# A change to a kernel

A Trainium2 kernel in raw Bass. Each change is traced through the code before it is run; then its result is given, and at the end why.

## The inputs

From the reference program:

~~~python
D_MODEL = 2048
BATCH = 1
SEQ = 256
DEPTH = 1
GRID_W = 64
CTX_LEN = 256
N_MIXERS = 2
S5_GROUP = 16
S5_GROUPS = D_MODEL // S5_GROUP
S5_STATE = 64
S5_DT_MIN = 0.001
S5_DT_MAX = 0.1
HG_HEADS = 16
HG_DK = D_MODEL // HG_HEADS
HG_DV = D_MODEL // HG_HEADS
HG_CHUNK = 32
MLP_HIDDEN = 4 * D_MODEL
NORM_EPS = 1e-6
DEPTH_2 = 2
CONV_DIM = D_MODEL // 2
CONV_GROUPS = 8
CONV_GROUP_DIM = CONV_DIM // CONV_GROUPS
CONV_WIDTH = 31
CONV_PAD = (CONV_WIDTH - 1) // 2
SGU_DIM = D_MODEL // 2
SGU_HEADS = 8
SGU_HEAD_DIM = SGU_DIM // SGU_HEADS
CHUNK = 128
IN_DIM = 2 * CONV_DIM + 2 * SGU_DIM
MIX_DIM = CONV_DIM + SGU_DIM
FNET_GROUPS = 8
FNET_GROUP_DIM = D_MODEL // FNET_GROUPS
D_FF = ((8 * D_MODEL + 3 * 256 - 1) // (3 * 256)) * 256
N_EVEN = (DEPTH_2 + 1) // 2
N_ODD = DEPTH_2 // 2
RMS_EPS = 1e-6
LN_EPS = 1e-5
_first_inputs = second_inputs
_narrow_inputs = second_inputs
_drawn_inputs = setup_inputs
def setup_inputs(seed=0):
    out = dict(first_inputs(seed))
    for name, value in second_inputs(seed + 1).items():
        if name != "x":
            out[name + "_2"] = value
    return out
def setup_inputs(seed=0):
    import zlib
    import numpy as np
    out = dict(_drawn_inputs(seed))
    spreads = {}
    factors = {}
    for name, (base, spread) in spreads.items():
        noise = np.random.default_rng([zlib.crc32(name.encode()), seed]).standard_normal(out[name].shape)
        drawn = base * np.exp(spread * noise) if base else spread * noise
        out[name] = __import__('jax').numpy.asarray(drawn.astype(out[name].dtype))
    for name, factor in factors.items():
        out[name] = (out[name] * factor).astype(out[name].dtype)
    return out
~~~

## The kernel

This version passes the check below. Parts that the changes do not touch are left out, as marked.

~~~python
from contextlib import ExitStack
import numpy as np
import concourse.bass as bass
from concourse import mybir
F32 = mybir.dt.float32
F32R = mybir.dt.float32r
I32 = mybir.dt.int32
ALU = mybir.AluOpType
ACT = mybir.ActivationFunctionType
AX = mybir.AxisListType
P = 128
D = 2048
KT = D // P
TOK = 256
# ... lines 15 to 21 left out
UK, UN = 4, 512
SLOTS = 4
NT = UN // P
# ... lines 25 to 57 left out
    def __init__(self, eng, sem, base=0):
        self.eng, self.sem, self.n, self.base = eng, sem, 0, base
# ... lines 60 to 64 left out
def two_layer_kernel(nc, a, out):
    ctx = ExitStack()
    with ctx:
# ... lines 68 to 83 left out
        xin = whole("xin", [P, KT, 2 * TOK], F32R)
# ... lines 85 to 160 left out
        w_hi = gm("w_hi", [P, SLOTS, UK * UN], F32R)
        w_lo = gm("w_lo", [P, SLOTS, UK * UN], F32R)
        hid_at = gm.at
        hid = gm("hid", [P, KT, 2 * TOK], F32R)
        y_at = gm.at
        y = gm("y", [P, KT, TOK])
        xr = gm("xr", [P, KT, TOK])
        tmp = gm("tmp", [P, 2, NT, TOK])
# ... lines 169 to 188 left out
        dft_c = dft[:, 0:4 * HALF].rearrange("p (a b) -> p a b", a=4)
        dft_t = dft[:, 4 * HALF:4 * HALF + 2 * TOK].rearrange("p (a b) -> p a b", a=2)
        dft_sign = dft[:, 4 * HALF + 2 * TOK:4 * HALF + 2 * TOK + 1]
# ... lines 192 to 197 stand in the diff
        w_mod = a["w_mod"][0].rearrange("(k p) n -> p k n", p=P)
        c_view = [a["s5_c_re"][0].rearrange("d (k g) h p -> k (g h) d p", g=GT),
                  a["s5_c_im"][0].rearrange("d (k g) h p -> k (g h) d p", g=GT)]
# ... lines 201 to 211 left out
        for v in par_src:
            n, done = v.shape[0], 0
# ... lines 214 to 245 left out
        FF = a["ffn_w_gate_2"].shape[2]
        FULL = FF // (KT * P)
        REST = FF % (KT * P) // UN
        MLP_PARTS = a["w_mlp_in"].shape[2] // (KT * P)
# ... lines 250 to 256 left out
        GLU, MLP = (0, 0), (32, 8)
        AB_IN = (MLP[0] + 32 * MLP_PARTS, MLP[1] + 8 * MLP_PARTS)
        AB_OUT = (AB_IN[0] + 32, AB_IN[1] + 8)
        FFN0 = (AB_OUT[0] + 16, AB_OUT[1] + 4)
        FFN_UNITS, FFN_BLOCKS = 48 * FULL + 8 * REST + 4 * REST, 12 * FULL + 2 * REST + 4
        FNET = (FFN0[0] + FFN_UNITS, FFN0[1] + FFN_BLOCKS)
# ... lines 263 to 285 stand in the diff
            def __init__(self, n, block, post, gain, shift, sq, to_xin):
                self.n, self.block, self.post, self.gain, self.shift = n, block, post, gain, shift
                self.sq, self.to_xin = sq, to_xin
                self.xn = NCK * [0, 1, 3, 5].index(n)
                self.x0 = X_SEAM.get(n)
        def pcol(name, off=0):
            return lambda k: par[:, cols[name] + off + k:cols[name] + off + k + 1]
        SEAMS = [
            Seam(0, MLP[1], lambda k: coef[:, k:k + 1], lambda k: coef[:, KT + k:KT + k + 1],
# ... lines 295 to 299 left out
        SEAMS = {s.n: s for s in SEAMS}
        RAW_GAIN = {2: pcol("ffn_g"), 4: pcol("ffn_g", KT)}
        def GEMM_SP(sp):
            def unit(u, slot, src, k, col, early=None):
                if early is not None and early < SLOTS:
                    sp.wait_ge(ada_unit, ADA_UNITS - SLOTS + early + 1)
                else:
                    sp.wait_ge(lo_ready, u - (SLOTS - 1))
                sp.dma_start(raw[:, slot, :, :], src[:, ds(k * UK, UK), ds(col, UN)]).then_inc(raw_ready[slot], 16)
# ... lines 309 to 333 left out
            sp.wait_ge(conv_in_ready, 1)
            sp.wait_ge(conv_in2_ready, 1)
# ... lines 336 to 339 left out
            def ffn(l, base):
                with sp.Fori(0, FULL) as q:
                    with sp.Fori(0, 4) as i:
                        block_(48 * q + (8 * i + base), w_gate[l], q * (4 * UN) + i * UN)
                        block_(48 * q + (8 * i + (base + 4)), w_up[l], q * (4 * UN) + i * UN)
                    with sp.Fori(0, 4) as i:
                        block_(48 * q + (4 * i + (base + 32)), w_down[l], i * UN, q * 4)
                b2 = base + 48 * FULL
                with sp.Fori(0, REST) as i:
                    block_(8 * i + b2, w_gate[l], i * UN + FULL * 4 * UN)
                    block_(8 * i + (b2 + 4), w_up[l], i * UN + FULL * 4 * UN)
                b3 = b2 + 8 * REST
                for v in range(4 * REST):
# ... lines 353 to 359 stand in the diff
            ffn(1, FFN1[0])
            for t in range(4):
                dh, th = divmod(t, 2)
# ... lines 363 to 366 left out
        def GEMM_PE(pe):
            def block_(u, blk, half, operand, ready=None, units=4, slot0=0, between=None):
                if not isinstance(blk, int):
                    pe.wait_ge(folded, blk + (-1))
                elif blk > 1:
                    pe.wait_ge(folded, blk - 1)
                for k in range(units):
                    slot = (slot0 + k) % SLOTS
                    if ready is not None:
                        ready(k)
                    pe.wait_ge(lo_ready, u + (k + 1))
# ... lines 378 to 387 stand in the diff
            def xin_from(base):
                return lambda k: pe.wait_ge(xin_ready, base + k + 1)
            def hid_from(part):
                return lambda k: pe.wait_ge(hid_ready, part + (k + 2))
            def seam(s):
                pe.wait_ge(folded, s.block - 1)
                if s.post:
                    for c in range(NCK):
                        pe.wait_ge(y_sq, NCK * s.n + c + 1)
# ... lines 397 to 399 left out
                for c in range(NCK):
                    pe.wait_ge(x_sq, NCK * s.n + c + 1)
# ... lines 402 to 404 left out
            def mixer():
                pe.wait_ge(folded, AB_OUT[1])
# ... lines 407 to 409 left out
                ins.then_inc(ws_tr, 1)
                pe.wait_ge(conv_dve, (8 - CONV_POOL) * W_CONV)
                pe.wait_ge(conv_pool, CONV_POOL * W_CONV)
# ... lines 413 to 419 stand in the diff
                pe.wait_ge(conv_sqd, 1)
                for k in range(8):
                    ins = pe.matmul(ps[k // 2][:, k % 2 * TOK:(k % 2 + 1) * TOK], ones, conv_sq[:, k, :], start=True, stop=True)
                ins.then_inc(conv_var, 1)
                pe.wait_ge(v_sqd, 1)
                for k in range(8):
                    ins = pe.matmul(ps[7][:, 0:TOK], ones, tmp[:, k // 4, k % 4, :], start=(k == 0), stop=(k == 7))
                ins.then_inc(v_var, 1)
                pe.wait_ge(v_out, 1)
                pe.wait_ge(conv_ms, 1)
# ... lines 430 to 432 left out
                ins.then_inc(v_tr, 1)
# ... lines 434 to 474 left out
            def ffn(base, n, hid0):
                u0, b0 = base
                def sum_of_squares():
                    pe.wait_ge(x_red, n)
                    for part in range(2):
                        ins = pe.matmul(ps[4][:, 0:TOK], ones, conv_tmp[:, part, :], start=(part == 0), stop=(part == 1))
                    ins.then_inc(x_sum, 1)
                def gate_up(u, blk):
                    block_(u, blk, 0, hid)
                    block_(u + 4, blk + 1, 1, hid)
                def down(q):
                    with pe.Fori(0, 2) as i:
                        for j in range(2):
                            block_(48 * q + (8 * i + (u0 + 32 + 4 * j)), 12 * q + (2 * i + (b0 + 8 + j)), j, xin,
                                   hid_from(4 * q + hid0))
                block_(u0, b0, 0, hid, xin_from(X_SEAM[n]), between=sum_of_squares)
                pe.wait_ge(x_ms, n + 1)
                block_(u0 + 4, b0 + 1, 1, hid)
                with pe.Fori(1, 4) as i:
                    gate_up(8 * i + u0, 2 * i + b0)
                down(0)
                with pe.Fori(1, FULL) as q:
                    with pe.Fori(0, 4) as i:
                        gate_up(48 * q + (8 * i + u0), 12 * q + (2 * i + b0))
                    down(q)
                u1, b1 = u0 + 48 * FULL, b0 + 12 * FULL
                with pe.Fori(0, REST) as i:
                    gate_up(8 * i + u1, 2 * i + b1)
                u2, b2 = u1 + 8 * REST, b1 + 2 * REST
                for c in range(4):
                    block_(u2 + REST * c, b2 + c, c % 2, xin, hid_from(hid0 + 4 * FULL), REST, REST * c % SLOTS)
# ... lines 506 to 548 left out
            for t in range(4):
                dh, th = divmod(t, 2)
                for k in range(8):
                    pe.wait_ge(xn_ready, SEAMS[5].xn + 2 * dh + k // 4 + 1)
                    ins = pe.transpose(ps[2 * t + k // 4][:, k % 4 * P:(k % 4 + 1) * P], hf[:, 8 * dh + k, th * P:(th + 1) * P], ident)
                ins.then_inc(final_tr, 1)
        def first_high_parts(act, slots):
            for slot in slots:
                act.wait_ge(raw_ready[slot], 16 * (ADA_UNITS // SLOTS + 1))
                act.activation(w_hi[:, slot, :], raw[:, slot, :, :].rearrange("p k n -> p (k n)"), ACT.Copy).then_inc(hi_ready, 1)
        def first_low_parts(dve, slots):
            for slot in slots:
                dve.wait_ge(hi_ready, slot + 1)
                dve.tensor_tensor(w_lo[:, slot, :], raw[:, slot, :, :].rearrange("p k n -> p (k n)"),
                                  w_hi[:, slot, :].bitcast(F32), ALU.subtract).then_inc(lo_ready, 1)
        def GEMM_ACT(act):
            def split_unit(u, slot, dma, early=False):
                act.wait_ge(raw_ready[slot], dma)
                if not early:
                    act.wait_ge(pe_unit, u - (SLOTS - 1))
                act.activation(w_hi[:, slot, :], raw[:, slot, :, :].rearrange("p k n -> p (k n)"), ACT.Copy).then_inc(hi_ready, 1)
            ADA_DMA = ADA_UNITS // SLOTS
            def split(grp, early=False, slots=range(SLOTS)):
                for slot in slots:
                    split_unit(4 * grp + slot, slot, 16 * grp + 16 * (ADA_DMA + 1), early)
# ... lines 574 to 580 stand in the diff
                for c in range(0 if s.to_xin else REST, NCK):
                    square_x(s, c)
                act.wait_ge(x_ms, s.n + 1)
                act.activation(rs[:, 1, :], rs[:, 1, :], ACT.Sqrt).then_inc(x_root, 1)
                if s.to_xin:
                    for c in range(NCK):
                        act.wait_ge(xn_ready, s.xn + c + 1)
                        if s.shift:
                            for k in range(CH * c, CH * (c + 1)):
                                ins = act.activation(hf[:, k, :], hf[:, k, :], ACT.Identity, bias=s.shift(k))
# ... lines 591 to 630 stand in the diff
                    square_x(s, c)
                if s.n != 5:
                    split(g2 + REST, slots=(0, 1))
                square_x(s, REST - 1)
                if s.n != 5:
                    split(g2 + REST, slots=(2, 3))
            def copy_x(b):
                act.wait_ge(x_rows_tr, b + 1)
                act.activation(xr[:, 8 * b:8 * b + 8, :].rearrange("p k t -> p (k t)"),
                               acc[:, 4 * (1 - b):4 * (1 - b) + 4, :].rearrange("p b n -> p (b n)"), ACT.Copy).then_inc(x_turned, 1)
            act.wait_ge(z_lo, KT)
            act.wait_ge(ada_done, 1)
            for i in range(4):
                for g in (2 * i + 1, 2 * i + 2):
# ... lines 645 to 678 stand in the diff
            act.activation(conv_sq[:, :, :], z[:, 0:8, :], ACT.Square).then_inc(conv_sqd, 1)
            act.wait_ge(v_centred, 1)
            act.activation(tmp[:, :, :, :].rearrange("p a b t -> p (a b) t"), z[:, 24:32, :], ACT.Square).then_inc(v_sqd, 1)
            act.wait_ge(v_ms, 1)
            act.activation(rs[:, 0, :], rs[:, 0, :], ACT.Sqrt).then_inc(v_root, 1)
            act.wait_ge(conv_ms, 1)
            act.activation(conv_sq[:, :, :], conv_sq[:, :, :], ACT.Sqrt).then_inc(conv_root, 1)
            act.wait_ge(v_tr, 1)
            act.activation(vt[:, :, :, :].rearrange("p n h c -> p (n h c)"), acc[:, 0:4, :].rearrange("p b n -> p (b n)"), ACT.Copy).then_inc(v_sb, 1)
            act.wait_ge(conv_normed, 1)
            for c in range(2):
                for k in range(CH * c, CH * (c + 1)):
                    ins = act.activation(z[:, k, :], z[:, k, :], ACT.Silu, bias=par[:, cols["cln_b"] + k:cols["cln_b"] + k + 1],
                                         scale=par[:, cols["cln_g"] + k:cols["cln_g"] + k + 1])
                ins.then_inc(conv_out, 1)
            for c in range(2):
                act.wait_ge(conv_out, c + 1)
                act.activation(xin[:, CH * c:CH * (c + 1), 0:TOK], z[:, CH * c:CH * (c + 1), :], ACT.Copy).then_inc(xin_hi, 1)
# ... lines 697 to 704 stand in the diff
                    act.wait_ge(f1_done, g + 1)
                    if g >= 2:
                        act.wait_ge(f2_done, g - 1)
                    src, dst = ps[2 * (g % 2)], tmp[:, g % 2, 0:2, :]
                    act.activation(dst[:, :, 0:HALF], src.rearrange("p (a t) -> p a t", a=2)[:, :, 0:HALF], ACT.Copy)
                    act.activation(dst[:, 0, HALF:TOK], src[:, P - 1:0:-1], ACT.Copy)
                    act.activation(dst[:, 1, HALF:TOK], src[:, TOK + P - 1:TOK:-1], ACT.Identity, scale=dft_sign).then_inc(f1_sb, 1)
# ... lines 712 to 719 stand in the diff
                act.activation(out_rows[:, t, :], acc[:, 2 * t:2 * t + 2, :].rearrange("p b n -> p (b n)"), ACT.Copy).then_inc(final_sb, 1)
        def GEMM_DVE(dve):
            MUL, ADD, SUB = ALU.mult, ALU.add, ALU.subtract
            def split(grp, slots=range(SLOTS)):
                for slot in slots:
# ... lines 725 to 734 stand in the diff
                return dve.tensor_tensor(dst[:, k, TOK:2 * TOK], src, dst[:, k, 0:TOK].bitcast(F32), SUB).then_inc(done, 1)
            def rsqrt(n, src, part, ms, root, done, width, eps):
                dve.tensor_scalar(rs[:, part, :], src, 1.0 / width, eps, MUL, ADD).then_inc(ms, 1)
                dve.wait_ge(root, n)
                dve.reciprocal(rs[:, part, :], rs[:, part, :]).then_inc(done, 1)
                dve.wait_ge(done, n)
            def seam(s):
                n = s.n
                if s.post:
                    dve.wait_ge(y_sum, n + 1)
                    rsqrt(n + 1, ps[0][:, 0:TOK], 0, y_ms, y_root, y_rs, D, EPS)
                    for c in range(NCK):
# ... lines 747 to 749 left out
                        dve.wait_ge(y_normed, NCK * n + c + 1)
                        dve.tensor_tensor(xr[:, chunk(c), :], xr[:, chunk(c), :], y[:, chunk(c), :], ADD).then_inc(x_new, 1)
                dve.wait_ge(x_sum, n + 1)
                rsqrt(n + 1, ps[1][:, 0:TOK], 1, x_ms, x_root, x_rs, D, EPS)
                for c in range(NCK + 1):
                    if c < NCK:
                        for k in range(CH * c, CH * (c + 1)):
                            ins = dve.scalar_tensor_tensor(hf[:, k, :], xr[:, k, :], s.gain(k), rs[:, 1, :], MUL, MUL)
                        ins.then_inc(xn_ready, 1)
# ... lines 759 to 761 left out
            def fourier(s):
# ... lines 763 to 765 left out
                def even_odd(c):
                    for k in range(CH * c, CH * (c + 1)):
                        ins = dve.scalar_tensor_tensor(hf[:, k, :], xr[:, k, :], s.gain(k), rs[:, 1, :], MUL, MUL)
                    ins.then_inc(xn_ready, 1)
                    dve.wait_ge(xn_ready, SEAMS[3].xn + c + 1)
                    low, high = hf[:, chunk(c), 1:P], hf[:, chunk(c), TOK - 1:P:-1]
                    dve.tensor_tensor(odd[:, chunk(c), 1:P], low, high, SUB).then_inc(f_odd, 1)
# ... lines 773 to 777 left out
                for g in range(8):
                    dve.wait_ge(f_hi, g + 1)
                    rest(xin, ps[4 + g % 2].rearrange("p (k t) -> p k t", k=2), slice(2 * g, 2 * g + 2), f_lo)
                    if g == 0:
                        even_odd(3)
            def hidden(n, c, half, dst):
                dve.wait_ge(hid_hi, n + 1)
                rest(dst, tmp[:, half], chunk(c), hid_ready)
            def join_raw(n, units, blk, bias):
# ... lines 787 to 801 stand in the diff
                    for k in range(CH * c, CH * (c + 1)):
                        ins = dve.scalar_tensor_tensor(hid[:, k, TOK:2 * TOK], xr[:, k, :], gain(k), hid[:, k, 0:TOK].bitcast(F32), MUL, SUB)
                    ins.then_inc(xin_ready, 1)
                    if c >= NCK - 2:
                        part = slice(0, CH * (NCK - 1)) if c == NCK - 2 else chunk(c)
                        dve.wait_ge(x_sq, NCK * n + c + 1)
# ... lines 808 to 852 stand in the diff
                    upto = REST * (c + 2) if c < 3 else REST * 4
                    for v in range(ahead, min(upto, REST * 4)):
                        split(g2 + v // SLOTS, [v % SLOTS])
# ... lines 856 to 864 stand in the diff
            dve.tensor_tensor(coef[:, 0:KT], ada[:, 0:KT], par[:, cols["mix_post"]:cols["mix_post"] + KT], MUL).then_inc(y_added, 1)
            dve.tensor_tensor(coef[:, 2 * KT:3 * KT], ada[:, 3 * KT:4 * KT], par[:, cols["mlp_post"]:cols["mlp_post"] + KT], MUL).then_inc(hid_ready, 1)
            dve.scalar_tensor_tensor(coef[:, KT:2 * KT], ada[:, 2 * KT:3 * KT], 1.0, par[:, cols["mlp_pre"]:cols["mlp_pre"] + KT],
                                     ADD, MUL).then_inc(coef_ready, 1)
            with dve.Fori(0, 4) as i:
                split(2 * i + 1)
# ... lines 871 to 878 stand in the diff
            seam(SEAMS[0])
            G = MLP[0] // 4
            with dve.Fori(0, MLP_PARTS) as q:
                with dve.Fori(0, 2) as i:
# ... lines 883 to 900 stand in the diff
                if first == 0:
                    for k in tiles:
                        dve.tensor_scalar(z[:, k, :], conv_in[:, k, 0:TOK], par[:, cols["dw_w"] + k:cols["dw_w"] + k + 1],
                                          par[:, cols["dw_b"] + k:cols["dw_b"] + k + 1], MUL, ADD).then_inc(conv_dve, 1)
                    first = 1
                before = (4 - CONV_POOL) * W_CONV if tiles[0] > CONV_POOL else 0
                with dve.Fori(first, last) as w:
                    for n, k in enumerate(tiles):
                        x, c = conv_in[:, k, ds(w, TOK)], par[:, ds(8 * w + (cols["dw_w"] + k), 1)]
                        dve.wait_ge(conv_dve, len(tiles) * w + (before + n + 1 - len(tiles)))
# ... lines 911 to 919 stand in the diff
                    convolve(first_half, 0, 16)
# ... lines 921 to 927 stand in the diff
                    convolve(second_half, 7 * (j - 4), min(7 * (j - 3), 26))
            convolve(second_half, 26, W_CONV)
            zc, zu, zv = z[:, 0:8, :], z[:, 16:24, :], z[:, 24:32, :]
            flat = "p k t -> p (k t)"
            lower = acc[:, 0:4, :].rearrange("p b n -> p (b n)")
            def wide(v):
                return v.unsqueeze(1).broadcast_to([P, 8, TOK])
            dve.wait_ge(conv_mean, 1)
            dve.scalar_tensor_tensor(zc.rearrange(flat), lower, -1.0 / P, zc.rearrange(flat), MUL, ADD).then_inc(conv_centred, 1)
            dve.wait_ge(v_mean, 1)
            dve.tensor_scalar(rs[:, 1, :], ps[4][:, 0:TOK], 1.0 / (8 * P), None, MUL).then_inc(v_mu, 1)
            dve.wait_ge(v_mu, 1)
            dve.tensor_tensor(zv, zv, wide(rs[:, 1, :]), SUB).then_inc(v_centred, 1)
            dve.wait_ge(conv_var, 1)
            dve.tensor_scalar(conv_sq[:, :, :].rearrange(flat), lower, 1.0 / P, LN_EPS, MUL, ADD).then_inc(conv_ms, 1)
            dve.wait_ge(v_var, 1)
            rsqrt(1, ps[7][:, 0:TOK], 0, v_ms, v_root, v_rs, 8 * P, LN_EPS)
            dve.tensor_tensor(zv, zv, wide(rs[:, 0, :]), MUL).then_inc(v_scaled, 1)
            dve.wait_ge(v_scaled, 1)
# ... lines 947 to 949 left out
            ins.then_inc(v_out, 1)
            dve.wait_ge(conv_root, 1)
            dve.reciprocal(conv_sq[:, :, :], conv_sq[:, :, :]).then_inc(conv_rs, 1)
            dve.wait_ge(conv_rs, 1)
            dve.tensor_tensor(zc, zc, conv_sq[:, :, :], MUL).then_inc(conv_normed, 1)
            for c in range(2):
                dve.wait_ge(mixed, c + 1)
                dve.tensor_tensor(z[:, 16 + CH * c:16 + CH * (c + 1), :].rearrange(flat), z[:, 16 + CH * c:16 + CH * (c + 1), :].rearrange(flat),
                                  acc[:, 4 + 2 * c:6 + 2 * c, :].rearrange("p b n -> p (b n)"), MUL).then_inc(gated, 1)
            for c in range(4):
# ... lines 960 to 970 stand in the diff
            pool.wait_ge(x_new, NCK)
            pool.memset(yflat, 0.0).then_inc(y_zero, 1)
# ... lines 973 to 979 stand in the diff
            step = 0
            for w in range(W_CONV):
                for k in range(CONV_POOL):
                    x, c = conv_in[:, k, w:w + TOK], par[:, cols["dw_w"] + 8 * w + k:cols["dw_w"] + 8 * w + k + 1]
                    if w == 0:
                        pool.tensor_scalar(z[:, k, :], x, c, par[:, cols["dw_b"] + k:cols["dw_b"] + k + 1],
                                           ALU.mult, ALU.add).then_inc(conv_pool, 1)
                    else:
                        pool.wait_ge(conv_pool, step - 1)
                        pool.tensor_scalar(conv_tmp[:, step % 2, :], x, c, None, ALU.mult).then_inc(conv_mul, 1)
# ... lines 990 to 998 stand in the diff
        BLOCK_COL = {MOD[b][v]: (1 - v) * D + b * UN for b in range(4) for v in range(2)}
        BLOCK_COL.update({m: 2 * D + n * UN for n, m in enumerate(ADA)})
        def ada_units(queue, m, units=range(UK)):
            col = BLOCK_COL[m]
            for k in units:
                if m:
                    queue.wait_ge(ada_unit, 4 * m + (k - 3))
                queue.dma_start(raw[:, k, :, :], w_mod[:, k * UK:(k + 1) * UK, col:col + UN]).then_inc(raw_ready[k], 16)
        @block.sync
        def _(sp):
# ... lines 1009 to 1017 left out
            def load_xs(half):
                for s in range(2):
                    sp.dma_start(xs[s * NCH:(s + 1) * NCH, :, :], xch[s][:, 4 * half:4 * half + 4, :]).then_inc(xs_in, 16)
# ... lines 1021 to 1064 left out
        def _(pe):
# ... lines 1066 to 1077 left out
            def select_b(n):
                ri, d = n % 2, n // 2
                for h in range(GRP):
                    bank = ps[3 + 2 * (n % 2) + h // 8]
# ... lines 1082 to 1772 left out
~~~

## The check

Each version is built for the chip and then run in the instruction-level simulator with its race detector on. The run must end, and the outputs must be finite and agree with the reference within bounds. A version can fail by a data race, a semaphore race, a deadlock, NaN or inf, wrong values, a read of memory that it has not written, or a refusal by the build. The simulator fills memory that was never written with NaN and refuses most reads of bytes that still belong to an earlier tile.

## Change 1, to the kernel above

~~~diff
--- before.py
+++ after.py
@@ -192,6 +192,7 @@
         odd = Region(hid_at + 16 * KB, hid_at + 24 * KB)("odd", [P, KT, P])
         acc = ctx.enter_context(nc.psum_tensor("acc", [P, 8, 512], F32))
         ps = [acc[:, i, :] for i in range(8)]
+        sums = [acc[:, 4 * h:4 * h + 4, 0:TOK] for h in range(2)]
         r_dram = nc.dram_tensor("r_scratch", [2, GT, GRP, 15 * GRP], F32, kind="Internal").ap()
         x2, ctx2 = a["x"][0], a["ctx"][0]
         xch = [ctx2.rearrange("(c j) d -> c j d", j=L), x2.rearrange("(c j) d -> c j d", j=L)]
@@ -263,23 +264,21 @@
         FFN1 = (FNET[0] + 16, FNET[1] + 4)
         UNITS, BLOCKS = FFN1[0] + FFN_UNITS, FFN1[1] + FFN_BLOCKS
         HID0, HID1 = 4 * MLP_PARTS, 4 * MLP_PARTS + 4 * FULL + REST
-        Y_MLP, Y_FFN0 = 1 + 4, 1 + 4 + 4 * MLP_PARTS
-        Y_FFN1 = Y_FFN0 + 4 * (FULL + 1)
         CH = 4
         NCK = KT // CH
         X_SEAM = {0: 0, 1: NCK, 2: 3 * NCK, 4: 4 * NCK}
         X_MIX = 2 * NCK
-        (hi_ready, lo_ready, pe_unit, x_turned, folded, gate_act, h_ready, hid_hi, hid_ready, y_added, y_zero, x_rows_in,
+        (hi_ready, lo_ready, pe_unit, x_turned, folded, gate_act, relu_done, hid_hi, hid_ready, y_added, y_zero, x_rows_in,
          x_rows_tr, coef_ready, xin_hi, xin_ready, y_sq, y_sum, y_ms, y_root, y_rs, y_normed, x_new, x_sq, x_sum,
-         x_ms, x_root, x_rs, xn_ready, xn_shifted, gate_sig, pad_zero, conv_in_ready, conv_in2_ready, conv_dve,
+         x_ms, x_root, x_rs, xn_ready, xn_shifted, pad_zero, conv_in_ready, conv_in2_ready, conv_dve,
          conv_pool, conv_mul, conv_mean, conv_centred, conv_sqd, conv_var, conv_ms, conv_root, conv_rs, conv_normed,
-         conv_out, u_gelu, v_gelu, v_mean, v_mu, v_centred, v_sqd, v_var, v_ms, v_root, v_rs, v_scaled, v_out, v_tr,
+         conv_out, v_mean, v_mu, v_centred, v_sqd, v_var, v_ms, v_root, v_rs, v_scaled, v_out, v_tr,
          v_sb, sgu_in, ws_tr, ws_sb, mixed, gated, dft_in, f1_done, f1_sb, f2_done, f_hi, f_lo, f_odd, f_even, final_tr, final_sb,
          x_red, scaled, out_done) = (sem(n) for n in """
-            hi_ready lo_ready pe_unit x_turned folded gate_act h_ready hid_hi hid_ready y_added y_zero x_rows_in x_rows_tr
+            hi_ready lo_ready pe_unit x_turned folded gate_act relu_done hid_hi hid_ready y_added y_zero x_rows_in x_rows_tr
             coef_ready xin_hi xin_ready y_sq y_sum y_ms y_root y_rs y_normed x_new x_sq x_sum x_ms x_root x_rs
-            xn_ready xn_shifted gate_sig pad_zero conv_in_ready conv_in2_ready conv_dve conv_pool conv_mul conv_mean
-            conv_centred conv_sqd conv_var conv_ms conv_root conv_rs conv_normed conv_out u_gelu v_gelu v_mean v_mu
+            xn_ready xn_shifted pad_zero conv_in_ready conv_in2_ready conv_dve conv_pool conv_mul conv_mean
+            conv_centred conv_sqd conv_var conv_ms conv_root conv_rs conv_normed conv_out v_mean v_mu
             v_centred v_sqd v_var v_ms v_root v_rs v_scaled v_out v_tr v_sb sgu_in ws_tr ws_sb mixed gated dft_in
             f1_done f1_sb f2_done f_hi f_lo f_odd f_even final_tr final_sb x_red scaled out_done""".split())
         class Seam:
@@ -353,7 +352,7 @@
                     unit(b3 + v, v % SLOTS, w_down[l], 4 * FULL + v % REST, v // REST * UN)
             ffn(0, FFN0[0])
             block_(FNET[0], w_fnet, 0)
-            sp.wait_ge(x_new, 4 * NCK)
+            sp.wait_ge(x_rs, 3)
             sp.dma_start(dft[:, :], a["c_dft"]).then_inc(dft_in, 16)
             with sp.Fori(1, 4) as i:
                 block_(4 * i + FNET[0], w_fnet, i * UN)
@@ -378,10 +377,10 @@
                     for q in range(UK):
                         for n in range(NT):
                             w = slice(q * UN + n * P, q * UN + (n + 1) * P)
-                            bank, kt = ps[4 * half + n], UK * k + q
-                            pe.matmul(bank, w_hi[:, slot, w], operand[:, kt, :], start=(kt == 0), stop=False)
-                            ins = pe.matmul(bank[:, 0:TOK], w_lo[:, slot, w], operand[:, kt, 0:TOK],
-                                            start=False, stop=(kt == UK * units - 1))
+                            o, kt = ps[4 * half + n][:, 0:TOK], UK * k + q
+                            pe.matmul(o, w_hi[:, slot, w], operand[:, kt, 0:TOK], start=(kt == 0), stop=False)
+                            pe.matmul(o, w_hi[:, slot, w], operand[:, kt, TOK:2 * TOK], start=False, stop=False)
+                            ins = pe.matmul(o, w_lo[:, slot, w], operand[:, kt, 0:TOK], start=False, stop=(kt == UK * units - 1))
                     ins.then_inc(pe_unit, 1)
                     if between is not None and k == 1:
                         between()
@@ -413,7 +412,6 @@
                 for k in range(8):
                     ins = pe.matmul(ps[k // 2][:, k % 2 * TOK:(k % 2 + 1) * TOK], ones, z[:, k, :], start=True, stop=True)
                 ins.then_inc(conv_mean, 1)
-                pe.wait_ge(v_gelu, 1)
                 for k in range(8):
                     ins = pe.matmul(ps[4][:, 0:TOK], ones, z[:, 24 + k, :], start=(k == 0), stop=(k == 7))
                 ins.then_inc(v_mean, 1)
@@ -574,7 +572,7 @@
             def seam(s):
                 if s.post:
                     for c in range(NCK):
-                        act.wait_ge(y_added, (Y_MLP, Y_FFN0)[s.n] - NCK + c + 1)
+                        act.wait_ge(*((y_added, c + 2) if s.n == 0 else (folded, s.block - NCK + c + 1)))
                         act.activation(s.sq[:, CH * c:CH * (c + 1), :], y[:, CH * c:CH * (c + 1), :], ACT.Square).then_inc(y_sq, 1)
                     act.wait_ge(y_ms, s.n + 1)
                     act.activation(rs[:, 0, :], rs[:, 0, :], ACT.Sqrt).then_inc(y_root, 1)
@@ -591,40 +589,40 @@
                             ins.then_inc(xn_shifted, 1)
                             act.wait_ge(xn_shifted, c + 1)
                         act.activation(xin[:, CH * c:CH * (c + 1), 0:TOK], hf[:, CH * c:CH * (c + 1), :], ACT.Copy).then_inc(xin_hi, 1)
-            def join_raw(n, grp):
+            def join_raw(n, grp, blk):
                 gain, k0 = RAW_GAIN[n], X_SEAM[n]
                 for c in range(NCK):
                     split(grp + 1 + c)
-                    act.wait_ge(x_new, NCK * n + c + 1)
+                    act.wait_ge(folded, blk + c + 1)
                     for k in range(CH * c, CH * (c + 1)):
                         ins = act.activation(hid[:, k, 0:TOK], xr[:, k, :], ACT.Identity, scale=gain(k))
                     ins.then_inc(xin_hi, 1)
                     act.activation(y[:, CH * c:CH * (c + 1), :], xr[:, CH * c:CH * (c + 1), :], ACT.Square).then_inc(x_sq, 1)
                 act.wait_ge(x_ms, n + 1)
                 act.activation(rs[:, 1, :], rs[:, 1, :], ACT.Sqrt).then_inc(x_root, 1)
-            def hidden(n, chunk, half, dst):
-                act.wait_ge(h_ready, n + 1)
+            def hidden(blk, chunk, half, dst):
+                act.wait_ge(folded, blk + 1)
                 act.activation(dst[:, ds(CH * chunk, CH) if not isinstance(chunk, int) else slice(CH * chunk, CH * (chunk + 1)), 0:TOK],
                                tmp[:, half], ACT.Copy).then_inc(hid_hi, 1)
             def square_x(s, c):
-                act.wait_ge(x_new, NCK * s.n + c + 1)
+                act.wait_ge(*((x_new, NCK * s.n + c + 1) if s.post else (folded, s.block - NCK + c + 1)))
                 act.activation(s.sq[:, CH * c:CH * (c + 1), :], xr[:, CH * c:CH * (c + 1), :], ACT.Square).then_inc(x_sq, 1)
-            def ffn(base, s, hid0):
-                g0, scaled0 = base[0] // 4, 2 * (hid0 - HID0)
-                def gate_up(grp, nth, n, chunk):
+            def ffn(base, s):
+                g0, b0 = base[0] // 4, base[1]
+                def gate_up(grp, blk, chunk):
                     split(grp + 1)
-                    act.wait_ge(scaled, nth + 1)
+                    act.wait_ge(folded, blk + 1)
                     act.activation(tmp[:, 0], tmp[:, 0], ACT.Silu).then_inc(gate_act, 1)
                     split(grp + 2)
-                    hidden(n, chunk, 1, xin)
+                    hidden(blk + 1, chunk, 1, xin)
                 with act.Fori(0, FULL) as q:
                     with act.Fori(0, 4) as i:
-                        gate_up(12 * q + (2 * i + g0), 8 * q + (2 * i + scaled0), 4 * q + (i + hid0), i)
+                        gate_up(12 * q + (2 * i + g0), 12 * q + (2 * i + b0), i)
                     with act.Fori(0, 4) as i:
                         split(12 * q + (i + (g0 + 9)))
-                g1, s1, h1 = g0 + 12 * FULL, scaled0 + 8 * FULL, hid0 + 4 * FULL
+                g1, b1 = g0 + 12 * FULL, b0 + 12 * FULL
                 with act.Fori(0, REST) as i:
-                    gate_up(2 * i + g1, 2 * i + s1, i + h1, i)
+                    gate_up(2 * i + g1, 2 * i + b1, i)
                 g2 = g1 + 2 * REST
                 for c in range(REST - 1):
                     split(g2 + 1 + c)
@@ -645,34 +643,35 @@
                     split(g, slots=(0, 1))
                     if g in (3, 4):
                         copy_x(g - 3)
-                    split(g, slots=(2, 3))
-                act.wait_ge(folded, 2 * i + 2)
-                act.activation(tmp[:, 1], tmp[:, 1], ACT.Sigmoid).then_inc(gate_act, 1)
+                    split(g, slots=(2,))
+                    if g == 2 * i + 2:
+                        act.wait_ge(pe_unit, 4 * g)
+                        act.wait_ge(folded, 2 * i + 1)
+                        act.wait_ge(y_added, i + 1)
+                        act.activation(tmp[:, 1], sums[1], ACT.Sigmoid).then_inc(folded, 1)
+                    split(g, slots=(3,))
             seam(SEAMS[0])
             G = MLP[0] // 4
             with act.Fori(0, MLP_PARTS) as q:
                 with act.Fori(0, 2) as i:
                     for j in range(2):
                         split(8 * q + (2 * i + (G + 1 + j)))
-                        hidden(4 * q + (2 * i + j), 2 * i + j, j, hid)
+                        act.wait_ge(pe_unit, 32 * q + (8 * i + (MLP[0] + 4 * j + 4)))
+                        act.wait_ge(hid_ready, 4 * q + (2 * i + (j + 1)))
+                        act.activation(tmp[:, j], sums[j], ACT.Relu).then_inc(relu_done, 1)
+                        hidden(8 * q + (2 * i + (MLP[1] + j)), 2 * i + j, j, hid)
                 with act.Fori(0, 4) as i:
                     split(8 * q + (i + (G + 5)))
             seam(SEAMS[1])
             G = AB_IN[0] // 4
-            for half in range(2):
-                split(G + 1 + 2 * half)
-                split(G + 2 + 2 * half)
-                act.wait_ge(folded, AB_IN[1] + 2 * half + 2)
-                gate = z[:, 8 + 4 * half:12 + 4 * half, :]
-                act.activation(gate, gate, ACT.Sigmoid).then_inc(gate_sig, 1)
-            with act.Fori(0, 2) as i:
-                split(i + (G + 5))
-            act.wait_ge(folded, AB_IN[1] + 6)
-            act.activation(z[:, 16:24, :], z[:, 16:24, :], ACT.Gelu).then_inc(u_gelu, 1)
-            with act.Fori(0, 2) as i:
-                split(i + (G + 7))
-            act.wait_ge(folded, AB_IN[1] + 8)
-            act.activation(z[:, 24:32, :], z[:, 24:32, :], ACT.Gelu).then_inc(v_gelu, 1)
+            for j in range(8):
+                split(G + 1 + j)
+                if j in (0, 2):
+                    continue
+                place, func = {1: (8, ACT.Sigmoid), 3: (12, ACT.Sigmoid)}.get(j, (4 * j, ACT.Gelu))
+                act.wait_ge(pe_unit, AB_IN[0] + 4 * j + 4)
+                act.wait_ge(folded, AB_IN[1] + j)
+                act.activation(z[:, place:place + 4, :], sums[j % 2], func).then_inc(folded, 1)
             act.wait_ge(ws_tr, 1)
             act.activation(wst[:, :, :], acc[:, 5:7, :].rearrange("p b (h q) -> p (b h) q", q=P), ACT.Copy).then_inc(ws_sb, 1)
             act.wait_ge(conv_centred, 1)
@@ -697,8 +696,8 @@
             for c in range(2):
                 act.wait_ge(gated, c + 1)
                 act.activation(xin[:, CH * (c + 2):CH * (c + 3), 0:TOK], z[:, 16 + CH * c:16 + CH * (c + 1), :], ACT.Copy).then_inc(xin_hi, 1)
-            join_raw(2, AB_OUT[0] // 4)
-            ffn(FFN0, SEAMS[3], HID0)
+            join_raw(2, AB_OUT[0] // 4, AB_OUT[1])
+            ffn(FFN0, SEAMS[3])
             seam(SEAMS[3])
             for g in range(9):
                 if g < 8:
@@ -712,8 +711,8 @@
                 if g:
                     act.wait_ge(f2_done, g)
                     act.activation(xin[:, 2 * g - 2:2 * g, 0:TOK], ps[4 + (g - 1) % 2].rearrange("p (k t) -> p k t", k=2), ACT.Copy).then_inc(f_hi, 1)
-            join_raw(4, FNET[0] // 4)
-            ffn(FFN1, SEAMS[5], HID1)
+            join_raw(4, FNET[0] // 4, FNET[1])
+            ffn(FFN1, SEAMS[5])
             seam(SEAMS[5])
             for t in range(4):
                 act.wait_ge(final_tr, t + 1)
@@ -725,10 +724,13 @@
                     dve.wait_ge(hi_ready, 4 * grp + (slot + 1))
                     dve.tensor_tensor(w_lo[:, slot, :], raw[:, slot, :, :].rearrange("p k n -> p (k n)"),
                                       w_hi[:, slot, :].bitcast(F32), SUB).then_inc(lo_ready, 1)
-            def fold(units_done, half, dst, done=None):
+            def fold(units_done, half, dst):
                 dve.wait_ge(pe_unit, units_done)
-                dve.tensor_reduce(dst, acc[:, 4 * half:4 * half + 4, :].rearrange("p a (t b) -> p a b t", t=2),
-                                  AX.X, ADD).then_inc(folded, 1)
+                dve.tensor_copy(dst, sums[half]).then_inc(folded, 1)
+            def fold_into(units_done, blk, half, dst):
+                dve.wait_ge(pe_unit, units_done)
+                dve.wait_ge(folded, blk)
+                dve.tensor_tensor(dst, dst, sums[half], ADD).then_inc(folded, 1)
             def chunk(c):
                 return slice(CH * c, CH * (c + 1)) if isinstance(c, int) else ds(CH * c, CH)
             def rest(dst, src, k, done):
@@ -787,15 +789,14 @@
                 gain, grp = RAW_GAIN[n], units // 4
                 for c in range(NCK):
                     split(grp + 1 + c, range(SLOTS if c < NCK - 1 else SLOTS - 1))
-                    dve.wait_ge(x_new, NCK * n + c)
-                    fold(units + 4 * c + 4, c % 2, tmp[:, c % 2])
-                    dve.wait_ge(folded, blk + c + 1)
                     if bias:
+                        dve.wait_ge(pe_unit, units + 4 * c + 4)
+                        dve.wait_ge(folded, blk + c)
                         for k in range(CH * c, CH * (c + 1)):
-                            ins = dve.scalar_tensor_tensor(xr[:, k, :], tmp[:, c % 2, k % CH, :], bias(k), xr[:, k, :], ADD, ADD)
-                        ins.then_inc(x_new, 1)
+                            ins = dve.scalar_tensor_tensor(xr[:, k, :], sums[c % 2][:, k % CH, :], bias(k), xr[:, k, :], ADD, ADD)
+                        ins.then_inc(folded, 1)
                     else:
-                        dve.tensor_tensor(xr[:, chunk(c), :], xr[:, chunk(c), :], tmp[:, c % 2], ADD).then_inc(x_new, 1)
+                        fold_into(units + 4 * c + 4, blk + c, c % 2, xr[:, chunk(c), :])
                     if c == NCK - 1:
                         split(grp + NCK, [SLOTS - 1])
                     dve.wait_ge(xin_hi, X_SEAM[n] + c + 1)
@@ -808,45 +809,34 @@
                         dve.tensor_reduce(conv_tmp[:, c - (NCK - 2), :], y[:, part, :].rearrange("p k t -> p t k"), AX.X, ADD).then_inc(x_red, 1)
                 dve.wait_ge(x_sum, n + 1)
                 rsqrt(n + 1, ps[4][:, 0:TOK], 1, x_ms, x_root, x_rs, D, EPS)
-            def add_to_y(units, blk, half, c, n, hidden_before):
-                dve.wait_ge(hid_ready, hidden_before)
-                dve.wait_ge(y_added, n)
-                fold(units, half, tmp[:, half])
-                dve.wait_ge(folded, blk + 1)
-                dve.tensor_tensor(y[:, chunk(c), :], y[:, chunk(c), :], tmp[:, half], ADD).then_inc(y_added, 1)
-            def ffn(base, s, hid0, gate0, y0, zeros):
+            def ffn(base, s, hid0, gate0):
                 u0, b0 = base
-                g0, scaled0 = u0 // 4, 2 * (hid0 - HID0)
+                g0 = u0 // 4
                 rstd = rs[:, 1, :].unsqueeze(1).broadcast_to([P, NT, TOK])
-                def gate_up(grp, blk, nth, n, gate, c, added):
+                def gate_up(grp, blk, n, gate, c):
                     split(grp + 1)
-                    dve.wait_ge(y_added, added)
                     dve.wait_ge(hid_ready, n + 1)
-                    fold(4 * grp + 4, 0, tmp[:, 0])
-                    dve.wait_ge(folded, blk + 1)
+                    dve.wait_ge(pe_unit, 4 * grp + 4)
+                    dve.wait_ge(folded, blk)
+                    dve.tensor_tensor(tmp[:, 0], sums[0], rstd, MUL).then_inc(folded, 1)
+                    split(grp + 2, (0,))
+                    dve.wait_ge(gate_act, gate + 1)
                     dve.tensor_tensor(tmp[:, 0], tmp[:, 0], rstd, MUL).then_inc(scaled, 1)
-                    split(grp + 2)
-                    fold(4 * grp + 8, 1, tmp[:, 1])
-                    dve.wait_ge(folded, blk + 2)
-                    dve.tensor_tensor(tmp[:, 1], tmp[:, 1], rstd, MUL).then_inc(scaled, 1)
-                    dve.wait_ge(gate_act, gate + 1)
-                    dve.wait_ge(scaled, nth + 2)
-                    dve.tensor_tensor(tmp[:, 1], tmp[:, 1], tmp[:, 0], MUL).then_inc(h_ready, 1)
+                    split(grp + 2, (1, 2, 3))
+                    dve.wait_ge(pe_unit, 4 * grp + 8)
+                    dve.wait_ge(scaled, gate + 1)
+                    dve.tensor_tensor(tmp[:, 1], sums[1], tmp[:, 0], MUL).then_inc(folded, 1)
                     hidden(n, c, 1, xin)
                 with dve.Fori(0, FULL) as q:
                     with dve.Fori(0, 4) as i:
-                        gate_up(12 * q + (2 * i + g0), 12 * q + (2 * i + b0), 8 * q + (2 * i + scaled0), 4 * q + (i + hid0),
-                                4 * q + (i + gate0), i, 4 * q + y0)
-                    dve.wait_ge(y_zero, zeros)
+                        gate_up(12 * q + (2 * i + g0), 12 * q + (2 * i + b0), 4 * q + (i + hid0), 4 * q + (i + gate0), i)
                     with dve.Fori(0, 2) as i:
                         for j in range(2):
                             split(12 * q + (2 * i + (g0 + 9 + j)))
-                            add_to_y(48 * q + (8 * i + (u0 + 36 + 4 * j)), 12 * q + (2 * i + (b0 + 8 + j)), j, 2 * i + j,
-                                     4 * q + (2 * i + (y0 + j)), 4 * q + (hid0 + 5))
-                g1, b1, h1, y1 = g0 + 12 * FULL, b0 + 12 * FULL, hid0 + 4 * FULL, y0 + 4 * FULL
-                s1 = scaled0 + 8 * FULL
+                            fold_into(48 * q + (8 * i + (u0 + 36 + 4 * j)), 12 * q + (2 * i + (b0 + 8 + j)), j, xr[:, chunk(2 * i + j), :])
+                g1, b1, h1 = g0 + 12 * FULL, b0 + 12 * FULL, hid0 + 4 * FULL
                 with dve.Fori(0, REST) as i:
-                    gate_up(2 * i + g1, 2 * i + b1, 2 * i + s1, i + h1, i + (gate0 + 4 * FULL), i, y1)
+                    gate_up(2 * i + g1, 2 * i + b1, i + h1, i + (gate0 + 4 * FULL), i)
                 g2, b2 = g1 + 2 * REST, b1 + 2 * REST
                 ahead = SLOTS
                 for c in range(4):
@@ -856,9 +846,7 @@
                     ahead = max(ahead, min(upto, REST * 4))
                     if c == 3 and s.n != 5:
                         split(g2 + REST, (0, 1, 2))
-                    add_to_y(4 * g2 + REST * (c + 1), b2 + c, c % 2, c, y1 + c, h1 + REST + 1)
-                    dve.wait_ge(y_added, y1 + c + 1)
-                    dve.tensor_tensor(xr[:, chunk(c), :], xr[:, chunk(c), :], y[:, chunk(c), :], ADD).then_inc(x_new, 1)
+                    fold_into(4 * g2 + REST * (c + 1), b2 + c, c % 2, xr[:, chunk(c), :])
                 if s.n != 5:
                     split(g2 + REST, (3,))
             dve.wait_ge(ada_done, 1)
@@ -871,8 +859,7 @@
                 dve.wait_ge(y_added, i + 1)
                 fold(8 * i + 4, 0, tmp[:, 0])
                 split(2 * i + 2)
-                fold(8 * i + 8, 1, tmp[:, 1])
-                dve.wait_ge(gate_act, i + 1)
+                dve.wait_ge(folded, 2 * i + 2)
                 dve.tensor_tensor(y[:, chunk(i), :], tmp[:, 0], tmp[:, 1], MUL).then_inc(y_added, 1)
             dve.wait_ge(coef_ready, 1)
             dve.wait_ge(x_turned, 2)
@@ -883,18 +870,15 @@
                     for j in range(2):
                         n = 4 * q + (2 * i + j)
                         split(8 * q + (2 * i + (G + 1 + j)))
-                        dve.wait_ge(y_added, 4 * q + Y_MLP)
-                        dve.wait_ge(hid_ready, n + 1)
-                        fold(32 * q + (8 * i + (MLP[0] + 4 * j + 4)), j, tmp[:, j])
-                        dve.wait_ge(folded, 8 * q + (2 * i + (MLP[1] + j + 1)))
-                        dve.scalar_tensor_tensor(tmp[:, j], tmp[:, j], 0.0, tmp[:, j], ALU.max, MUL).then_inc(h_ready, 1)
+                        dve.wait_ge(relu_done, n + 1)
+                        dve.wait_ge(folded, 8 * q + (2 * i + (MLP[1] + j)))
+                        dve.scalar_tensor_tensor(tmp[:, j], sums[j], 0.0, tmp[:, j], ALU.max, MUL).then_inc(folded, 1)
                         hidden(n, 2 * i + j, j, hid)
                 dve.wait_ge(y_zero, 1)
                 with dve.Fori(0, 2) as i:
                     for j in range(2):
                         split(8 * q + (2 * i + (G + 5 + j)))
-                        add_to_y(32 * q + (8 * i + (MLP[0] + 20 + 4 * j)), 8 * q + (2 * i + (MLP[1] + 4 + j)), j, 2 * i + j,
-                                 4 * q + (2 * i + (Y_MLP + j)), 4 * q + 5)
+                        fold_into(32 * q + (8 * i + (MLP[0] + 20 + 4 * j)), 8 * q + (2 * i + (MLP[1] + 4 + j)), j, y[:, chunk(2 * i + j), :])
             seam(SEAMS[1])
             G = AB_IN[0] // 4
             def convolve(tiles, first, last):
@@ -911,9 +895,10 @@
                         dve.scalar_tensor_tensor(z[:, k, :], x, c, z[:, k, :], MUL, ADD).then_inc(conv_dve, 1)
             first_half, second_half = range(CONV_POOL, 4), range(4, 8)
             for j in range(8):
-                place = (0, 8, 4, 12, 16, 20, 24, 28)[j]
                 split(G + 1 + j)
-                fold(AB_IN[0] + 4 * j + 4, j % 2, z[:, place:place + 4, :])
+                if j in (0, 2):
+                    dve.wait_ge(folded, AB_IN[1] + j)
+                    fold(AB_IN[0] + 4 * j + 4, 0, z[:, 4 * (j // 2):4 * (j // 2) + 4, :])
                 if j == 2:
                     dve.wait_ge(conv_in_ready, 1)
                     dve.wait_ge(pad_zero, 1)
@@ -921,7 +906,7 @@
                 if j == 3:
                     convolve(first_half, 16, W_CONV)
                 if j == 4:
-                    dve.wait_ge(gate_sig, 2)
+                    dve.wait_ge(folded, AB_IN[1] + 4)
                     dve.tensor_tensor(conv_in[:, 4:8, PAD:PAD + TOK], z[:, 4:8, :], z[:, 12:16, :], MUL).then_inc(conv_in2_ready, 1)
                     dve.wait_ge(conv_in2_ready, 1)
                 if j >= 4:
@@ -960,11 +945,11 @@
                 dve.wait_ge(xin_hi, X_MIX + c + 1)
                 rest(xin, z[:, CH * c:CH * (c + 1), :] if c < 2 else z[:, 8 + CH * c:8 + CH * (c + 1), :], chunk(c), xin_ready)
             join_raw(2, AB_OUT[0], AB_OUT[1], None)
-            ffn(FFN0, SEAMS[3], HID0, 4, Y_FFN0, 2)
+            ffn(FFN0, SEAMS[3], HID0, 0)
             fourier(SEAMS[3])
             dve.wait_ge(f2_done, 8)
             join_raw(4, FNET[0], FNET[1], pcol("fnet_b"))
-            ffn(FFN1, SEAMS[5], HID1, 4 + HID1 - HID0, Y_FFN1, 3)
+            ffn(FFN1, SEAMS[5], HID1, HID1 - HID0)
             seam(SEAMS[5])
         def GEMM_POOL(pool):
             yflat = y[:, :, :].rearrange("p k t -> p (k t)")
@@ -973,7 +958,7 @@
             pool.wait_ge(x_new, 2 * NCK)
             pool.memset(conv_in[:, :, 0:PAD], 0.0)
             pool.memset(conv_in[:, :, PAD + TOK:], 0.0).then_inc(pad_zero, 1)
-            pool.wait_ge(gate_sig, 1)
+            pool.wait_ge(folded, AB_IN[1] + 2)
             pool.tensor_tensor(conv_in[:, 0:4, PAD:PAD + TOK], z[:, 0:4, :], z[:, 8:12, :], ALU.mult).then_inc(conv_in_ready, 1)
             pool.wait_ge(pad_zero, 1)
             pool.wait_ge(conv_in_ready, 1)
@@ -990,9 +975,6 @@
                         pool.wait_ge(conv_mul, step + 1 - CONV_POOL)
                         pool.tensor_tensor(z[:, k, :], z[:, k, :], conv_tmp[:, step % 2, :], ALU.add).then_inc(conv_pool, 1)
                     step += 1
-            for n in (2, 4):
-                pool.wait_ge(x_rs, n + 1)
-                pool.memset(yflat, 0.0).then_inc(y_zero, 1)
         block = ctx.enter_context(nc.Block())
         MOD = [(0, 1), (2, 3), (6, 8), (10, 12)]
         ADA = [4, 5, 7, 9, 11] + list(range(13, 24))
~~~

### Trace

1. Hunks in order.
 - `sums[h]` views `acc[:, 4h:4h+4, 0:TOK]`.
 - The Y counters go, and semaphores `h_ready`, `gate_sig`, `u_gelu`, `v_gelu` go; `relu_done` comes.
 - SP: the dft load waits `x_rs` 3 in place of `x_new` 16.
 - PE: three 256-column matmuls per tile into columns 0:256; the `v_gelu` wait is removed.
 - ACT: Sigmoid, Relu and Gelu read PSUM; most `x_new`/`y_added` waits become `folded`.
 - DVE: `fold` becomes a copy, `fold_into` accumulates into y or xr, and gate_up is rewritten.
 - POOL: the conv gate waits `folded` AB_IN[1]+2; two y memsets are removed.

2. PE accumulation. `start=(kt == 0)` stands only on the first of the three matmuls; the next two add hi·lo and lo·hi into the same 256 columns. The Trainium skill says a first matmul clears written bits over its whole 2 KiB bank. Each n has its own bank, `ps[4*half+n]`, so no open group is disturbed. The last w_lo matmul carries stop, and `pe_unit` follows it in PE program order. The old fold added the same three products, so the values agree.

3. `folded` now has two incrementing engines. Can a wait be met by the wrong increment? Modulation, i=0: DVE `fold(4,0)` gives 1; ACT waits `folded` 1 and `pe_unit` 8, then Sigmoid gives 2; DVE waits 2, multiplies, `y_added` 2. For i=1 the fold gives 3 and ACT gives 4; for i=3, 7 and 8. Each increment waits for its predecessor or follows it on one engine. PE block b waits b-1, so block 2 overwrites half 0 only after 1. Chained.

4. Could the modulation loop stall? At g=2 ACT splits slots 0..2 (slot 2 needs `pe_unit` 7), then waits `pe_unit` 8. Those units need lo parts of group 1, which DVE splits before the fold. DVE's `split(2)` stops at slot 3 until ACT passes Sigmoid, and Sigmoid needs only fold 1 and `y_added` 1, both already issued. At g=4 `copy_x(1)` precedes Sigmoid of block 3. In the old order fold of block 3 also came after DVE's `split(4)`, whose slots 2,3 came after `copy_x(1)`, so the hidden transposes cannot need `folded` 4. No cycle.

5. tmp[:,1] in modulation: ACT overwrites it after `y_added` i+1, which follows the previous multiply. Seam 0 waits `y_added` c+2: coef contributes 1, chunk c the next. Counts match.

6. MLP, q=0,i=0,j=0: ACT waits `pe_unit` 36 and `hid_ready` 1 (supplied by coef), Relu sums[0]→tmp[:,0], `relu_done` 1. DVE waits it and `folded` 8, then max(sums,0)·tmp, giving 9. Both engines read the same banks, in order, by `relu_done`. One PSUM tensor input and one SBUF input: legal for VectorE. ACT `hidden` waits 9, `hid_hi` 1, DVE `rest`, `hid_ready` 2. For j=1: 10. The down blocks fold at 13..16.

7. The old up-path wait `y_added 4q+Y_MLP` kept the next part's fold from overwriting tmp before the last down add had read it; `fold_into` no longer goes through tmp. For q=1, `hidden` waits `folded` 8+8+1=17, reached only after all four down folds (16). The chain also keeps hid from overwrite while the previous part's down matmuls read it.

8. `fold_into` for y: the `y_zero` 1 wait stays, and each add waits `folded` blk, which also orders the same-engine read of y. Seam 1 squares chunk c at `folded` block-NCK+c+1, in the last q. Seam 1's block argument is in left-out lines; PE's `folded, s.block - 1` and seam 0's `MLP[1]` fit the next block's index.

9. AB_IN: DVE j=0→z 0:4 (+1); ACT j=1→z 8:12 (+2); DVE j=2 waits +2→z 4:8 (+3); ACT j=3→12:16 (+4); ACT j=4..7→16,20,24,28 (+5..+8). Places match the old tuple. Pool's +2 covers z 0:4 and 8:12; DVE's +4 covers 4:8 and 12:16. DVE emits fold j=2 before its convolution, so ACT j=3 is not starved; ACT issues `split(G+5)` before waiting for block 4. PE's mixer waits `folded, AB_OUT[1]` = +8, so both Gelu halves are complete without `v_gelu`.

10. join_raw(2): DVE adds sums into xr, `folded` blk+c+1; ACT then writes hid and squares; DVE's re-read of xr waits `xin_hi`, which follows that. With bias the first input is PSUM, the other xr in SBUF. Bank 4: the `between` matmuls wait `x_red`, after the last fold, and the next half-1 block waits `x_ms`.

11. FFN gate_up, first trip: tmp0 = g·r (+1); ACT Silu, `gate_act` 1; DVE waits it, tmp0·r, `scaled` 1; then waits `scaled` 1, tmp1 = u·tmp0 (+2). This is silu(g·r)·r·u, the old product. `gate_act` lost its four modulation increments and gate0 became 0. FULL=2, REST=3 give 11 gates; the second FFN starts at HID1-HID0=11. `scaled` is now once per gate: consistent. DVE `split(grp+2,(0,))` needs ACT slot 0, which ACT does after Silu, already unblocked by +1.

12. tmp1 is rewritten only after `hid_ready` n+1, so both readers are finished. `hidden` overwrites xin after `folded`, past the preceding down blocks.

13. Down blocks add into xr. Are earlier readers finished? DVE waits `x_sq` for c=3 in join_raw, and ACT runs its chunks in order. With REST=3 the last folds are b2+1..b2+4 = FNET[1], which is what `square_x` expects.

14. dft now loads after `x_rs` 3, a count that comes long before `x_new` 16 would have come. Its address is in left-out lines. If it lies over y: y's last use is join_raw's squares, reduced before `x_sum` and `x_rs` 3, and the pool zeroing is gone. SP also passes the first FNET block, whose last unit waits `lo_ready` FNET[0], so hid and tmp reads of gate_up are past too. join_raw(4) writes y after folds that follow the transform's matmuls.

15. Remaining `x_new` waits printed: pool 4 and 8, `square_x` for post seams; the two post seams supply 8. Unprinted lines cannot be checked for removed names.

16. No printed line shows a fault. The riskiest accesses are the shared `folded` count, closed by `act.wait_ge(folded, AB_IN[1] + j)` with its DVE counterparts, and the early dft load, closed by `sp.wait_ge(x_rs, 3)` if dft overlays y. The forecast is a pass.

Verdict before the run: it passes the check (chance of passing: 82 in 100).

### Result

The version passed the check. It also gave the right result on a Trainium2 chip.

## Why change 1 passed

A near version deadlocked:

~~~text
DeadlockException: Deadlock detected!
simulate(): machine quiescent with 41 timeline(s) still parked — deadlock:
  core 0 I-16592: parked on SemWait { wait: SyncWait { sync_type: semaphore, id: 111, ant_name: Some("raw_ready0"), wait_mode: sem_ge_imm, wait_value: Some(1120), wait_reg: None }, receive_overhead_ns: 4 }
  core 0 I-19066: parked on SemWait { wait: SyncWait { sync_type: semaphore, id: 204, ant_name: Some("conv_in_ready"), wait_mode: sem_ge_imm, wait_value: Some(1), wait_reg: None }, receive_overhead_ns: 11 }
[cut]
~~~

From that version to this one:

~~~diff
--- before.py
+++ after.py
@@ -271,5 +271,5 @@
         (hi_ready, lo_ready, pe_unit, x_turned, folded, gate_act, relu_done, hid_hi, hid_ready, y_added, y_zero, x_rows_in,
          x_rows_tr, coef_ready, xin_hi, xin_ready, y_sq, y_sum, y_ms, y_root, y_rs, y_normed, x_new, x_sq, x_sum,
-         x_ms, x_root, x_rs, xn_ready, xn_shifted, gate_sig, pad_zero, conv_in_ready, conv_in2_ready, conv_dve,
+         x_ms, x_root, x_rs, xn_ready, xn_shifted, pad_zero, conv_in_ready, conv_in2_ready, conv_dve,
          conv_pool, conv_mul, conv_mean, conv_centred, conv_sqd, conv_var, conv_ms, conv_root, conv_rs, conv_normed,
          conv_out, v_mean, v_mu, v_centred, v_sqd, v_var, v_ms, v_root, v_rs, v_scaled, v_out, v_tr,
@@ -278,5 +278,5 @@
             hi_ready lo_ready pe_unit x_turned folded gate_act relu_done hid_hi hid_ready y_added y_zero x_rows_in x_rows_tr
             coef_ready xin_hi xin_ready y_sq y_sum y_ms y_root y_rs y_normed x_new x_sq x_sum x_ms x_root x_rs
-            xn_ready xn_shifted gate_sig pad_zero conv_in_ready conv_in2_ready conv_dve conv_pool conv_mul conv_mean
+            xn_ready xn_shifted pad_zero conv_in_ready conv_in2_ready conv_dve conv_pool conv_mul conv_mean
             conv_centred conv_sqd conv_var conv_ms conv_root conv_rs conv_normed conv_out v_mean v_mu
             v_centred v_sqd v_var v_ms v_root v_rs v_scaled v_out v_tr v_sb sgu_in ws_tr ws_sb mixed gated dft_in
@@ -907,5 +907,5 @@
                     convolve(first_half, 16, W_CONV)
                 if j == 4:
-                    dve.wait_ge(gate_sig, 2)
+                    dve.wait_ge(folded, AB_IN[1] + 4)
                     dve.tensor_tensor(conv_in[:, 4:8, PAD:PAD + TOK], z[:, 4:8, :], z[:, 12:16, :], MUL).then_inc(conv_in2_ready, 1)
                     dve.wait_ge(conv_in2_ready, 1)
@@ -959,5 +959,5 @@
             pool.memset(conv_in[:, :, 0:PAD], 0.0)
             pool.memset(conv_in[:, :, PAD + TOK:], 0.0).then_inc(pad_zero, 1)
-            pool.wait_ge(gate_sig, 1)
+            pool.wait_ge(folded, AB_IN[1] + 2)
             pool.tensor_tensor(conv_in[:, 0:4, PAD:PAD + TOK], z[:, 0:4, :], z[:, 8:12, :], ALU.mult).then_inc(conv_in_ready, 1)
             pool.wait_ge(pad_zero, 1)
~~~

The easiest place to break is the retirement of `gate_sig`. This change replaces the ACT code that incremented it with Sigmoids straight from PSUM that end in `.then_inc(folded, 1)`. Every reader of the gate had to move to `folded`.

Pool's `pool.wait_ge(folded, AB_IN[1] + 2)` follows the DVE copy into z 0:4 (+1) and the ACT Sigmoid into z 8:12 (+2). DVE's `dve.wait_ge(folded, AB_IN[1] + 4)` follows +3 and +4. ACT and DVE wait on each other's counts, so the counts come in order.

The near version still had `pool.wait_ge(gate_sig, 1)` and `dve.wait_ge(gate_sig, 2)`, with no printed increment of `gate_sig`. The rule comes from the code: a `wait_ge` for 1 or more on a semaphore that nothing increments never ends.

The message shows `conv_in_ready` parked at 1. Only Pool's multiply behind that wait raises it, and DVE waits for it at j = 2, after `split(G + 3)`. `raw_ready0` at 1120 is 70 transfers. With ADA_UNITS 96 (24 printed blocks of 4 units), that is group 45, which is G + 5 for AB_IN, so it is likely ACT's `split` at j = 4, starved because SP's load of unit 180 waits for `lo_ready` 177, and DVE, held at its `conv_in_ready` wait, has raised it only to 176. The message does not name the engines.

The trace in hindsight. The forecast was right. Step 9 decided it: "Pool's +2 covers z 0:4 and 8:12; DVE's +4 covers 4:8 and 12:16", which recounts correctly, as does the mixer's +8. Step 3's `folded` chain and step 11's `gate_act` recount (11 gates, gate0 at 0) also hold. Step 8 rested on seam 1's block argument and step 14 on the address of dft, both left out; step 15 left removed names in unprinted lines open. The pass in simulator and on chip settles these for this run. The trace named no fault.

To carry over. When a change removes the instructions that increment a semaphore, list every wait on it on all engines, and check that each now waits on a count that its producers reach and that covers the same writes.
